# A change to a kernel

A Trainium2 kernel in raw Bass. Each change is traced through the code before it is run; then its result is given, and at the end why.

## The inputs

From the reference program:

~~~python
D_MODEL = 1024
BATCH = 1
SEQ = 1024
DEPTH = 1
DEC_BATCH = 8
DEC_SEQ = 16
PAST_LEN = 1024
CHUNK = 64
D_MIX = D_MODEL
D_ATTN = D_MIX // 2
D_POOL = D_MIX - D_ATTN
HEAD_DIM = 64
N_Q_HEADS = D_ATTN // HEAD_DIM
N_KV_HEADS = 2
Q_PER_KV = N_Q_HEADS // N_KV_HEADS
D_KV = N_KV_HEADS * HEAD_DIM
WINDOW = 128
WIN_CHUNKS = WINDOW // CHUNK
ROPE_THETA = 10000.0
POOL_WINDOWS = (2, 4, 8, 16)
N_POOL_GROUPS = len(POOL_WINDOWS)
POOL_GROUP = D_POOL // N_POOL_GROUPS
POOL_HIST = max(POOL_WINDOWS) - 1
D_IN = D_ATTN + 2 * D_KV + D_ATTN + D_POOL + D_POOL
LN_EPS = 1e-5
DN_ALPHA = (2 * DEPTH) ** 0.25
DN_BETA = (8 * DEPTH) ** -0.25
NEG_INF = -1e30
kernel_name = "hybrid_swa_sink_pool_streaming_step"
_drawn_inputs = setup_inputs
def setup_inputs(seed: int = 0) -> dict:
    key = jax.random.key(seed)
    ks = jax.random.split(key, 16)
    f32 = jnp.float32
    rows = min(WINDOW, PAST_LEN)
    nrm = lambda k, s, sc: jax.random.normal(k, s, f32) * sc
    w_in = nrm(ks[7], (DEPTH, D_MODEL, D_IN), D_MODEL ** -0.5)
    v0 = D_ATTN + D_KV
    w_in = w_in.at[:, :, v0:v0 + D_KV].multiply(DN_BETA)
    return {
        "x_prompt": nrm(ks[0], (BATCH, SEQ, D_MODEL), 1.0),
        "x_sample": nrm(ks[1], (DEC_BATCH, DEC_SEQ, D_MODEL), 1.0),
        "cache_k": nrm(ks[2], (DEPTH, DEC_BATCH, rows, N_KV_HEADS, HEAD_DIM), 1.0),
        "cache_v": nrm(ks[3], (DEPTH, DEC_BATCH, rows, N_KV_HEADS, HEAD_DIM), DN_BETA),
        "state_pool": nrm(ks[4], (DEPTH, DEC_BATCH, POOL_HIST, D_POOL), 1.0),
        "c_prompt": nrm(ks[5], (BATCH, D_MODEL), 1.0),
        "c_sample": nrm(ks[6], (DEC_BATCH, D_MODEL), 1.0),
        "w_ada": nrm(ks[8], (DEPTH, D_MODEL, 3 * D_MODEL), 0.5 * D_MODEL ** -0.5),
        "b_ada": nrm(ks[9], (DEPTH, 3 * D_MODEL), 0.02),
        "w_in": w_in,
        "attn_sinks": nrm(ks[10], (DEPTH, N_Q_HEADS), 0.5),
        "w_pool": nrm(ks[11], (DEPTH, N_POOL_GROUPS, POOL_GROUP, POOL_GROUP), POOL_GROUP ** -0.5),
        "pool_scale": 1.0 + nrm(ks[12], (DEPTH, D_POOL), 0.1),
        "w_out": nrm(ks[13], (DEPTH, D_MIX, D_MODEL), DN_BETA * D_MIX ** -0.5),
        "ln_g": 1.0 + nrm(ks[14], (DEPTH, D_MODEL), 0.05),
        "ln_b": nrm(ks[15], (DEPTH, D_MODEL), 0.02),
    }
def setup_inputs(seed=0):
    import zlib
    import numpy as np
    out = dict(_drawn_inputs(seed))
    spreads = {}
    factors = {'state_pool': 5.01, 'attn_sinks': 8.0, 'pool_scale': 8.0, 'ln_b': 2.869}
    for name, (base, spread) in spreads.items():
        noise = np.random.default_rng([zlib.crc32(name.encode()), seed]).standard_normal(out[name].shape)
        drawn = base * np.exp(spread * noise) if base else spread * noise
        out[name] = __import__('jax').numpy.asarray(drawn.astype(out[name].dtype))
    for name, factor in factors.items():
        out[name] = (out[name] * factor).astype(out[name].dtype)
    return out
~~~

## The kernel

This version passes the check below. Parts that the changes do not touch are left out, as marked.

~~~python
import concourse.bass as bass
from concourse import mybir
import numpy as np
F32 = mybir.dt.float32
F32R = mybir.dt.float32r
ALU = mybir.AluOpType
ACT = mybir.ActivationFunctionType
AX = mybir.AxisListType
P = 128
D = 1024
SEQ = 1024
NSEQ = 8
LS = 16
TOK = SEQ + NSEQ * LS
KT = D // P
TILES = TOK // P
NCH = 3
CW = TOK // NCH
PW2 = SEQ - 2 * CW
HD = 64
QB = 64
NQ = 16
WIN = 128
# ... lines 24 to 27 left out
EPS = 1e-5
SCALE = HD ** -0.5
# ... lines 30 to 36 stand in the diff
GROUPS = [3, 2, 1, 0]
U_BLK = [10 + 2 * GROUPS.index(g) for g in range(4)]
# ... lines 39 to 45 stand in the diff
        units += [("k", 0, c), ("v", 0, c)]
    units += [("ga", j, c) for j in range(4) for c in range(NCH)]
# ... lines 48 to 62 left out
UNITS = unit_list()
NU = len(UNITS)
BLOCK_OF = {"k": [K_BLK], "v": [V_BLK], "ga": GA_BLK, "q": Q_BLK, "u": U_BLK, "gp": GP_BLK}
def block_of(n):
    kind, j, _ = UNITS[n]
    return BLOCK_OF[kind][j] if kind in BLOCK_OF else None
LAST_UNIT = {block_of(n): n for n in range(NU) if block_of(n) is not None}
FIRST_UNIT = {block_of(n): n for n in reversed(range(NU)) if block_of(n) is not None}
LAST_PROJ = max(LAST_UNIT.values())
FREED_BY_ACT = ("v", "u", "r")
def freed_count(n):
    act = UNITS[n][0] in FREED_BY_ACT
    return act, sum((UNITS[m][0] in FREED_BY_ACT) == act for m in range(n + 1))
def count(kinds, n):
    return sum(UNITS[m][0] in kinds for m in range(n + 1))
def unit_index(kind, j, c):
    return UNITS.index((kind, j, c))
# ... lines 80 to 90 stand in the diff
    nk = min(i + 1, 3) * QB
    return min(nk, WIN), max(nk - WIN, 0)
# ... lines 93 to 95 left out
NEW = WIN - QB
OUTPUTS = [(t, 512 * half, 512) for t in range(TILES) for half in range(2)]
OUTPUTS[-1:] = [(TILES - 1, 512, 256), (TILES - 1, 768, 256)]
# ... lines 99 to 105 stand in the diff
                histT, ln_g, ln_b, ident_d, sel_d, ebc_d, brow_d, cos_d, sin_d,
                y_out, kT_out, vT_out, upT_out, usT_out, kcT_out, vc_out):
    top = [nc.sbuf_base + 31 & ~31]
    def place(name, shape, dt=F32, at=None):
        size = 4
        for s in shape[1:]:
            size *= s
        if at is None:
            at = top[0]
            top[0] = (at + size + 31) & ~31
        return nc.alloc_sbuf_tensor_at(name, shape, dt, offset=at)
    def region(size):
        at = top[0]
        top[0] = (at + size + 31) & ~31
        return at
    r_h = region(2 * KT * TOK * 4)
    h_hi = place("h_hi", [P, KT, TOK], F32R, at=r_h)
    h_lo = place("h_lo", [P, KT, TOK], F32R, at=r_h + KT * TOK * 4)
# ... lines 124 to 141 stand in the diff
    vT = place("vT", [P, TOK], at=r_p)
# ... lines 143 to 149 stand in the diff
    rt2 = place("rt2", [P, 2, CW], at=r_u + 2 * CW * 4)
    cosT = place("cosT", [P, TOK], at=r_u + 4 * CW * 4)
# ... lines 152 to 157 left out
    w_raw = place("w_raw", [P, RAW, KT, P])
# ... lines 159 to 168 left out
    w_hi = place("w_hi", [P, 2, KT, P], F32R, at=r_hl)
    w_lo = place("w_lo", [P, 2, KT, P], F32R, at=r_hl + 2 * KT * P * 4)
    m_hi = place("m_hi", [P, 2, KT, P], F32R, at=r_hl)
    m_lo = place("m_lo", [P, 2, KT, P], F32R, at=r_hl + 2 * KT * P * 4)
    part = place("part", [P, 2, 512])
# ... lines 174 to 176 left out
    ident = place("ident", [P, P])
# ... lines 178 to 181 left out
    cpad = place("cpad", [P, KT, 32])
    bT = place("bT", [P, 24])
    shT = place("shT", [P, KT, 9])
    s1T = place("s1T", [P, KT, 9])
# ... lines 186 to 195 left out
    rstd = place("rstd", [P, 2 * TILES])
    nmr = place("nmr", [P, 2 * TILES])
# ... lines 198 to 207 left out
    proj_ps = nc.alloc_psum_tensor("proj_ps", [P, 3, 512], F32)
    s_ps = nc.alloc_psum_tensor("s_ps", [P, 2, 512], F32)
    t_ps = nc.alloc_psum_tensor("t_ps", [P, 2, 512], F32)
    o_ps = nc.alloc_psum_tensor("o_ps", [P, 512], F32)
    sem = nc.alloc_semaphore
# ... lines 213 to 219 stand in the diff
    ld_hist = sem("ld_hist"); ld_ln = sem("ld_ln")
    ld_xf = [sem(f"ld_xf{i}") for i in range(2)]
    st_y = [sem(f"st_y{i}") for i in range(2)]
# ... lines 223 to 235 stand in the diff
        return slice(CW * c, CW * (c + 1))
# ... lines 237 to 243 stand in the diff
        def _(sp):
            sp.dma_start(cT[:], cT_d).then_inc(ld_c, 16)
# ... lines 246 to 265 stand in the diff
            def load_kv(p):
                pair = slice(2 * p, 2 * p + 2)
                sp.dma_start(Ks[:, p], kcT[pair].rearrange("s p t -> p s t")).then_inc(ld_kv[p], 16)
                sp.dma_start(Vs[:, p], vc[pair].rearrange("s p d -> p s d")).then_inc(ld_kv[p], 16)
# ... lines 270 to 278 left out
            def store_u(s):
                g = GROUPS[s]
# ... lines 281 to 318 stand in the diff
            load_w(6)
            load_w(7)
            load_w(8)
            sp.wait_ge(rope_done, NCH)
            sp.dma_start(kT_out, kT[:, SEQ - WIN:TOK]).then_inc(st_k, 16)
            sp.wait_ge(act_free, NCH)
            sp.dma_start(vT_out, vT[:, SEQ - WIN:TOK]).then_inc(st_v, 16)
# ... lines 326 to 352 left out
            sp.wait_ge(unit_done, LAST_PROJ + 1)
            sp.dma_start(lnG[:], ln_g.to_broadcast([P, D])).then_inc(ld_ln, 16)
# ... lines 355 to 361 stand in the diff
                sp.dma_start(xf[:, t % 2, :], x_all[t]).then_inc(ld_xf[t % 2], 16)
# ... lines 363 to 365 left out
            last = TILES - 1
# ... lines 367 to 377 left out
        def _(pe):
            def ada(a, slices=range(KT)):
                if a < 4:
                    w = wada[a]
                else:
                    w = wada_late
# ... lines 384 to 398 stand in the diff
                pe.wait_ge(ada_evac, a + 1)
                if a:
                    pe.wait_ge(mod_done, a)
# ... lines 402 to 428 stand in the diff
                    dd = sB if j % 2 == 0 else sA
                    mm = pe.matmul(bank[:, 0:CW], wp[:, j, :], dd[:, cols(c)], start=True, stop=True)
                elif kind == "r":
                    pe.wait_ge(ld_brow, 16)
                    mm = pe.matmul(bank[:], ebc[:, j, :], part[:, c, :], start=True, stop=True)
# ... lines 434 to 462 stand in the diff
                    if m < 4:
                        c = 4 * m + i
                        w = P if c < NQ - 1 else QB
                        mm = pe.transpose(t_ps[0:w, m % 2, P * i:P * (i + 1)], vT[:, QB * c:QB * c + w], ident[:])
                    else:
                        t0 = SEQ + LS * (4 * (m - 4) + i)
                        mm = pe.transpose(t_ps[0:NEW + LS, m % 2, P * i:P * (i + 1)], vT[:, t0 - NEW:t0 + LS], ident[:])
# ... lines 470 to 570 left out
            def output(ms, k):
                for m in ms:
# ... lines 573 to 576 left out
                    pe.matmul(o, m_hi[:, t % 2, k, :], wo_lo[:, k, w], start=False, stop=False)
# ... lines 578 to 612 stand in the diff
                for i in SLOTS.get(n, []):
                    slot(i)
            pe.wait_ge(mhi_done, 1)
            pe.wait_ge(mlo_v, 1)
            wait_bank(NU)
            wait_bank(NU + 1)
# ... lines 619 to 624 left out
            for m in range(2, len(OUTPUTS)):
# ... lines 626 to 631 left out
                else:
                    pe.wait_ge(g_done, m - 2)
# ... lines 634 to 637 left out
        @block.scalar
# ... lines 639 to 660 stand in the diff
                    act.wait_ge(unit_done, LAST_UNIT[b - 2] + 1)
                act.activation(w_hi[:, b % 2], w_raw[:, b % RAW], ACT.Copy).then_inc(whi_done, 1)
            def evac_unit(n):
                kind, j, c = UNITS[n]
# ... lines 665 to 719 left out
            def mixed_high(t):
                act.wait_ge(mix_done, 2 * t + 2 if t < TILES - 1 else NSTEP)
                act.wait_ge(dve_free, freed_count(unit_index("z", GROUPS[3], t // 3))[1])
                if t >= 2:
                    act.wait_ge(y_done, 2 * (t - 1))
                act.activation(m_hi[:, t % 2], mixed[:, :, P * t:P * (t + 1)], ACT.Copy).then_inc(mhi_done, 1)
# ... lines 726 to 761 stand in the diff
            after = {7: 4, 11: 5}
            for n in range(6, NU):
# ... lines 764 to 787 left out
        def _(dve):
            steps = [0]
            def link(ins):
                steps[0] += 1
                ins.then_inc(dve_step, 1)
                dve.wait_ge(dve_step, steps[0])
            def stats(t, src):
                b = t % 2
                dve.bn_stats(bnst[:, b, 0:6], src[:, 0:512])
                link(dve.bn_stats(bnst[:, b, 6:12], src[:, 512:1024]))
                mean_var(t)
            def mean_var(t, pieces=2):
                b = t % 2
                link(dve.bn_aggr(mv[:, b, :], bnst[:, b, 0:6 * pieces]))
# ... lines 802 to 850 stand in the diff
                if kind in ("v", "u", "r"):
                    return
                if kind in ("k", "q"):
# ... lines 854 to 870 left out
                    last = dve.tensor_tensor(qP[:, nq * c:nq * c + pw // QB, j, :], a, b, ALU.add)
                    if c == 2:
                        a, b = (x[:, r, pw:CW].rearrange("p (s t) -> p s t", t=LS) for x in (rt1, rt2))
                        last = dve.tensor_tensor(qS[:, :, j, :], a, b, ALU.add)
                    last.then_inc(rope_done, 1)
                elif kind in ("ga", "gp"):
# ... lines 877 to 884 stand in the diff
                    dve.wait_ge(unit_done, n + 1)
                    dve.wait_ge(dve_free, freed_count(unit_index("gp", j, c))[1])
                    dst = mixed[:, 4 + j, cols(c)]
                    dve.scalar_tensor_tensor(dst, src, psc2[:, j:j + 1], dst, ALU.mult, ALU.mult).then_inc(dve_free, 1)
# ... lines 889 to 964 left out
            dve.memset(mhalf[:], -0.5).then_inc(consts_v, 1)
            dve.wait_ge(thc_done, 1)
            dve.scalar_tensor_tensor(cpad[:, :, 0:9], thc[:], 1.0, cT[:], ALU.add, ALU.mult).then_inc(c_done, 1)
            for m in range(HIST):
                last = dve.memset(invc[:, m:m + 1], 1.0 / (m + 1))
            link(last)
# ... lines 971 to 1009 stand in the diff
                if n == 9:
# ... lines 1011 to 1014 left out
                kind, j, c = UNITS[n]
# ... lines 1016 to 1029 left out
            for m, (t, w0, n) in enumerate(OUTPUTS):
                row = 0 if t < TILES - 1 else 1
                w = slice(w0, w0 + n)
                r = yr[:, t % 2, w]
                dve.wait_ge(y_done, m + 1)
# ... lines 1035 to 1041 stand in the diff
                dve.wait_ge(g_done, m + 1)
                dve.wait_ge(ld_xf[t % 2], 16 * (t // 2 + 1))
                dve.scalar_tensor_tensor(r, xf[:, t % 2, w], ALPHA, r, ALU.mult, ALU.add).then_inc(r_done, 1)
                dve.wait_ge(r_done, m + 1)
                size = 512 if t < TILES - 1 else 256
                for c in range(w0 // size, (w0 + n) // size):
                    last = dve.bn_stats(bnst[:, (TILES + t) % 2, 6 * c:6 * c + 6], yr[:, t % 2, size * c:size * (c + 1)])
# ... lines 1049 to 1062 left out
        def _(pool):
            steps = [0]
            def link(ins):
                steps[0] += 1
                ins.then_inc(pool_step, 1)
                pool.wait_ge(pool_step, steps[0])
            def inv_std(t):
                pool.wait_ge(stats_done, t + 1)
                power = pool.tensor_tensor(rstd[:, t:t + 1], veps[:, t:t + 1], mhalf[:], ALU.pow)
                if t < TILES:
                    link(power)
                    power = pool.tensor_tensor(nmr[:, t:t + 1], nmu[:, t:t + 1], rstd[:, t:t + 1], ALU.mult)
                power.then_inc(rstd_done, 1)
# ... lines 1076 to 1086 stand in the diff
                    pool.wait_ge(rope_done, 15)
                    link(pool.memset(uext[:, 0:HIST], 0.0))
                pool.wait_ge(act_free, freed_count(unit_index("u", g, 1 + part))[1])
# ... lines 1090 to 1094 left out
                for m in range(g + 1):
# ... lines 1096 to 1098 left out
                    ins = pool.tensor_tensor(dst[:, a:b], src[:, a:b], src[:, a - lag:b - lag], ALU.add)
# ... lines 1100 to 1103 left out
                    ins.then_inc(sum_done, 1)
            pool.wait_ge(consts_v, 1)
# ... lines 1106 to 1122 stand in the diff
                w_low(b)
# ... lines 1124 to 1138 left out
def projection_columns():
    perm = head_dims()
    pair = [np.r_[HD * j:HD * (j + 1), HD * (4 + j):HD * (5 + j)] for j in range(4)]
    qpair = [np.r_[HD * j + perm, HD * (4 + j) + perm] for j in range(4)]
    k = 512 + np.r_[perm, HD + perm]
    v = 640 + np.arange(P)
# ... lines 1145 to 1150 stand in the diff
    inv = (10000.0 ** (-np.arange(half) / half)).astype(np.float32)
    ang = (inv[:, None] * pos[None, :]).astype(np.float64)
# ... lines 1153 to 1156 left out
    ident = np.eye(P, dtype=np.float32)
# ... lines 1158 to 1167 left out
def kernel(x_prompt, x_sample, cache_k, cache_v, state_pool, c_prompt, c_sample, w_ada, b_ada, w_in, attn_sinks, w_pool,
# ... lines 1169 to 1171 left out
    A = np.asarray
    cos, sin, ident, sel, ebc = tables()
# ... lines 1174 to 1178 left out
    pair = np.concatenate([np.r_[HD * j:HD * (j + 1), HD * (4 + j):HD * (5 + j)] for j in range(4)])
    arrays = {
# ... lines 1181 to 1187 stand in the diff
        "pscale_d": A(pool_scale)[0].reshape(4, P).T,
        "sinkp_d": np.repeat(sinks.reshape(4, 2).T, QB, axis=0),
        "sinks_d": np.tile(np.repeat(sinks.reshape(2, 4).T, LS, axis=0), (2, 1)),
# ... lines 1191 to 1221 left out
~~~

## The check

Each version is built for the chip and then run in the instruction-level simulator with its race detector on. The run must end, and the outputs must be finite and agree with the reference within bounds. A version can fail by a data race, a semaphore race, a deadlock, NaN or inf, wrong values, a read of memory that it has not written, or a refusal by the build. The simulator fills memory that was never written with NaN and refuses most reads of bytes that still belong to an earlier tile.

## Change 1, to the kernel above

~~~diff
--- before.py
+++ after.py
@@ -30,7 +30,6 @@
 UE = HIST + SEQ
 UW = UE + NSEQ * (HIST + LS)
 UB = (UW + 7) // 8 * 8
-ADA = [0, 2, 1, 3, 4, 5]
 K_BLK, V_BLK = 0, 1
 GA_BLK = [2, 3, 4, 5]
 Q_BLK = [6, 7, 8, 9]
@@ -39,7 +38,7 @@
 GP_BLK = [11 + 2 * GROUPS.index(g) for g in range(4)]
 NBLK = 18
 RAW = 4
-XS = 6
+HX = 5
 def unit_list():
     units = []
     for c in range(NCH):
@@ -80,11 +79,15 @@
 GATES = [n for n in range(NU) if UNITS[n][0] in ("ga", "gp")]
 PLACES = [n for n in range(28, LAST_PROJ) if block_of(n) is not None] + [NU - 1] + [NU + m for m in range(1, 2 * TILES)]
 SLOTS = {PLACES[4 * s // 3]: [s] for s in range(NSTEP + 2)}
-H_ORDER = [(c, g) for pair in ((0, 1), (2, 3)) for c in range(2) for g in pair] + [(2, g) for g in range(4)]
-POOL_LOW = [(0, 0), (0, 2), (1, 2), (2, 0), (2, 2)]
-EARLY = 3
-def low_count(c, g):
-    return sum((x in POOL_LOW) == ((c, g) in POOL_LOW) for x in H_ORDER[:H_ORDER.index((c, g)) + 1])
+T_ORDER = [("p", c, k) for c in range(2) for k in range(4)] + [("p", c, k) for a in (4, 6) for c in range(2) for k in (a, a + 1)]
+T_ORDER += [("s", 2, 0)] + [("p", 2, k) for k in range(4)] + [("s", 2, 1)] + [("p", 2, k) for k in range(4, KT)]
+HI_ORDER = T_ORDER[:16] + [T_ORDER[m] for m in (17, 16, 18, 19, 20, 22, 21, 23, 24, 25)]
+LOW_ORDER = [x for x in T_ORDER if x[0] == "p"]
+SPARE_UNIT = 2
+BANK_BEFORE = {5: 3, 6: 0}
+DVE_LOW = 3
+def hi_count(x):
+    return HI_ORDER.index(x) + 1
 def keys_of(i):
     if i >= NQ:
         return WIN, LS
@@ -99,7 +102,7 @@
 POOL_WO = (3, 4)
 def wo_low_count(k):
     same = sum((x in POOL_WO) == (k in POOL_WO) for x in range(k + 1))
-    return NBLK + same if k in POOL_WO else same
+    return NBLK - DVE_LOW + same if k in POOL_WO else same
 def seconds(i):
     return sum(keys_of(s)[1] > 0 for s in range(i + 1))
 def hybrid_step(nc, x_all, cT_d, bT_d, w_ada, w_in, w_out, w_pool, pscale_d, sinkp_d, sinks_d, kcT, vc, kc_tail, vc_tail,
@@ -124,18 +127,18 @@
     wo_hi = place("wo_hi", [P, KT, D], F32R, at=r_h)
     wo_lo = place("wo_lo", [P, KT, D], F32R, at=r_h + KT * TOK * 4)
     r_mx = region(KT * TOK * 4)
-    xnT = place("xnT", [P, KT, TOK], at=r_mx)
+    xs = place("xs", [P, TILES, D], at=r_mx)
     mixed = place("mixed", [P, KT, TOK], at=r_mx)
     r_q = region(4 * TOK * 4)
     qP = place("qP", [P, NQ, 4, QB], at=r_q)
     qS = place("qS", [P, NSEQ, 4, LS], at=r_q + NQ * 4 * QB * 4)
-    xs = place("xs", [P, XS, D], at=r_q)
     wada_late = place("wada_late", [P, KT, 512], at=r_q)
     wada = [place(f"wada{i}", [P, KT, 512], at=r_h + o * TOK * 4) for i, o in enumerate((0, KT, KT // 2, KT + KT // 2))]
-    r_a = top[0]
+    r_v = top[0]
     Vc = place("Vc", [P, NQ, P])
+    hx = place("hx", [P, HX, CW], at=r_v)
+    assert HX * CW <= (NQ - 1) * P
     r_p = top[0]
-    assert r_q + XS * D * 4 <= r_p
     Pb = place("Pb", [P, 2, 4, 192])
     PT1 = place("PT1", [P, 512])
     PT2 = place("PT2", [P, 512])
@@ -143,7 +146,9 @@
     r_k = top[0]
     kT = place("kT", [P, TOK])
     th = place("th", [P, 2, CW])
+    r_ks = top[0]
     Ks = place("Ks", [P, NSP, 2, WIN])
+    hs = place("hs", [P, 2, KT // 2, P], at=r_ks)
     Vs = place("Vs", [P, NSP, 2, P])
     r_u = region(3 * UB * 4)
     rt1 = place("rt1", [P, 2, CW], at=r_u)
@@ -213,7 +218,7 @@
     ld_c = sem("ld_c"); ld_id = sem("ld_id"); ld_small = sem("ld_small"); ld_cs = sem("ld_cs"); ld_brow = sem("ld_brow")
     ld_ada = [[sem(f"ld_ada{i}_{h}") for h in range(2)] for i in range(4)]
     ld_late = sem("ld_late")
-    ld_x = [sem(f"ld_x{i}") for i in range(XS)]
+    ld_x = [sem(f"ld_x{i}") for i in range(TILES)]
     ld_w = [sem(f"ld_w{i}") for i in range(RAW)]
     ld_wo = [sem(f"ld_wo{k}") for k in range(KT)]
     ld_kv = [sem(f"ld_kv{i}") for i in range(NSP)]
@@ -223,13 +228,13 @@
     st_u = sem("st_u"); st_misc = sem("st_misc"); st_k = sem("st_k"); st_v = sem("st_v")
     ada_done = sem("ada_done"); sel_done = sem("sel_done"); xt_done = sem("xt_done"); unit_done = sem("unit_done")
     vt_done = sem("vt_done"); s_done = sem("s_done"); t_done = sem("t_done"); pv_done = sem("pv_done"); y_done = sem("y_done")
-    thc_done = sem("thc_done"); xn_done = sem("xn_done"); ada_evac = sem("ada_evac"); xte_hi = sem("xte_hi")
+    thc_done = sem("thc_done"); xn_done = sem("xn_done"); ada_evac = sem("ada_evac"); hs_done = sem("hs_done")
     hhi_done = sem("hhi_done"); whi_done = sem("whi_done"); act_free = sem("act_free"); th_done = sem("th_done")
     exp_done = sem("exp_done"); es_done = sem("es_done"); pt1_done = sem("pt1_done"); mhi_done = sem("mhi_done")
-    dve_step = sem("dve_step"); c_done = sem("c_done"); stats_done = sem("stats_done"); xte_lo = sem("xte_lo"); mod_done = sem("mod_done")
+    dve_step = sem("dve_step"); c_done = sem("c_done"); stats_done = sem("stats_done"); mod_done = sem("mod_done")
     hx_done = sem("hx_done"); hlo_v = sem("hlo_v"); dve_free = sem("dve_free"); rope_done = sem("rope_done")
     d_done = sem("d_done"); max_done = sem("max_done"); p_done = sem("p_done"); pt2_done = sem("pt2_done"); mix_done = sem("mix_done")
-    vte_done = sem("vte_done"); mlo_v = sem("mlo_v"); mlo_p = sem("mlo_p"); r_done = sem("r_done"); g_done = sem("g_done"); wlo_v = sem("wlo_v"); consts_v = sem("consts_v")
+    vte_done = sem("vte_done"); mlo_v = sem("mlo_v"); mlo_p = sem("mlo_p"); r_done = sem("r_done"); g_done = sem("g_done"); wlo_v = sem("wlo_v"); wlo_e = sem("wlo_e"); consts_v = sem("consts_v")
     pool_step = sem("pool_step"); rstd_done = sem("rstd_done"); wlo_done = sem("wlo_done"); hlo_p = sem("hlo_p"); sum_done = sem("sum_done")
     yb_done = sem("yb_done")
     def cols(c):
@@ -237,7 +242,12 @@
     def w_out_raw(k):
         return wo_raw[:, (NBLK + k) % RAW, :] if k < RAW else wo_rest[:, k - RAW, :]
     def unit_bank(n):
-        return s_ps[:, 0, :] if n == EARLY else proj_ps[:, n % 3, :]
+        return s_ps[:, 0, :] if n == SPARE_UNIT else proj_ps[:, 2 if n == SPARE_UNIT + 1 else n % 3, :]
+    def w_low_done(eng, b):
+        if b < DVE_LOW:
+            eng.wait_ge(wlo_e, b + 1)
+        else:
+            eng.wait_ge(wlo_done, b - DVE_LOW + 1)
     block = nc.Block()
     with block as block:
         @block.sync
@@ -246,20 +256,18 @@
             def load_ada(a):
                 for h in range(2):
                     k = slice(KT // 2 * h, KT // 2 * (h + 1))
-                    sp.dma_start(wada[a][:, k, :], w_ada[ADA[a]][:, k, :]).then_inc(ld_ada[a][h], 16)
+                    sp.dma_start(wada[a][:, k, :], w_ada[a][:, k, :]).then_inc(ld_ada[a][h], 16)
             def load_x(t):
-                if t >= XS:
-                    sp.wait_ge(xt_done, 2 * (t - XS + 1))
-                sp.dma_start(xs[:, t % XS, :], x_all[t]).then_inc(ld_x[t % XS], 16)
+                sp.dma_start(xs[:, t, :], x_all[t]).then_inc(ld_x[t], 16)
             def load_w(b):
                 if b >= RAW:
                     sp.wait_ge(whi_done, b - RAW + 1)
-                    sp.wait_ge(wlo_done, b - RAW + 1)
+                    w_low_done(sp, b - RAW)
                 sp.dma_start(w_raw[:, b % RAW], w_in[b]).then_inc(ld_w[b % RAW], 16)
             def load_w_out(k):
                 if k < RAW:
                     sp.wait_ge(whi_done, NBLK + k - RAW + 1)
-                    sp.wait_ge(wlo_done, NBLK + k - RAW + 1)
+                    w_low_done(sp, NBLK + k - RAW)
                 elif k == RAW:
                     sp.wait_ge(s_done, NQ)
                 sp.dma_start(w_out_raw(k), w_out[k]).then_inc(ld_wo[k], 16)
@@ -281,38 +289,37 @@
                 sp.wait_ge(act_free, freed_count(unit_index("u", g, NCH - 1))[1])
                 sp.dma_start(upT_out[g], uext[:, UE - HIST:UE]).then_inc(st_u, 16)
                 sp.dma_start(usT_out[g], samples_u()[:, :, LS:HIST + LS]).then_inc(st_u, 16)
-            load_ada(0)
             load_x(0)
+            load_x(1)
+            load_x(2)
             sp.dma_start(ident[:], ident_d).then_inc(ld_id, 16)
             sp.dma_start(sel[:], sel_d).then_inc(ld_id, 16)
             sp.dma_start(bT[:], bT_d).then_inc(ld_id, 16)
-            load_x(1)
-            load_x(2)
-            load_ada(1)
+            load_ada(0)
             load_w(0)
             load_w(1)
+            load_ada(1)
             load_x(3)
             load_x(4)
             load_x(5)
+            load_ada(2)
+            load_ada(3)
             load_x(6)
             load_x(7)
             load_x(8)
-            load_ada(2)
-            load_ada(3)
+            load_w(2)
             sp.dma_start(cosT[:], cos_d).then_inc(ld_cs, 16)
             sp.dma_start(sinT[:], sin_d).then_inc(ld_cs, 16)
-            load_w(2)
+            load_w(3)
             sp.dma_start(ebc[:], ebc_d).then_inc(ld_small, 16)
             sp.dma_start(wp[:], w_pool).then_inc(ld_small, 16)
             sp.dma_start(psc[:], pscale_d).then_inc(ld_small, 16)
             sp.dma_start(skp[:], sinkp_d).then_inc(ld_small, 16)
             sp.dma_start(sks[:], sinks_d).then_inc(ld_small, 16)
-            load_w(3)
-            sp.wait_ge(xt_done, 2 * TILES)
-            sp.dma_start(wada_late[:], w_ada[ADA[4]]).then_inc(ld_late, 16)
+            sp.dma_start(wada_late[:], w_ada[4]).then_inc(ld_late, 16)
             load_w(4)
             sp.wait_ge(ada_done, 5)
-            sp.dma_start(wada_late[:], w_ada[ADA[5]]).then_inc(ld_late, 16)
+            sp.dma_start(wada_late[:], w_ada[5]).then_inc(ld_late, 16)
             load_w(5)
             sp.wait_ge(ada_evac, 6)
             sp.dma_start(part[9:10, :, :], brow_d).then_inc(ld_brow, 16)
@@ -355,7 +362,7 @@
             sp.dma_start(lnB[:], ln_b.to_broadcast([P, D])).then_inc(ld_ln, 16)
             sp.wait_ge(whi_done, NBLK + KT)
             sp.wait_ge(wlo_v, KT - len(POOL_WO))
-            sp.wait_ge(wlo_done, NBLK + len(POOL_WO))
+            w_low_done(sp, NBLK + len(POOL_WO) - 1)
             for t in range(TILES):
                 if t >= 2:
                     sp.wait_ge(r_done, 2 * (t - 1))
@@ -384,15 +391,18 @@
                     pe.wait_ge(ld_late, 16 * (a - 3))
                 if a == 0:
                     pe.wait_ge(c_done, 1)
-                if a >= 2:
-                    pe.wait_ge(ada_evac, a - 1)
-                if a == 4:
-                    pe.wait_ge(act_free, freed_count(EARLY)[1])
+                if 1 <= a < 4:
+                    pe.wait_ge(ada_evac, a)
+                elif a == 4:
+                    pe.wait_ge(dve_free, freed_count(SPARE_UNIT)[1])
+                elif a == 5:
+                    pe.wait_ge(ada_evac, 4)
+                b = a % 2 if a >= 4 else 1
                 for k in slices:
                     if a < 4 and k % (KT // 2) == 0:
                         pe.wait_ge(ld_ada[a][k // (KT // 2)], 16)
                     g = 32 * (k % 4)
-                    mm = pe.matmul(s_ps[g:g + 32, a % 2, :], cpad[:, k, :], w[:, k, :], start=(k < 4), stop=(k >= 4), tile_position=(0, g))
+                    mm = pe.matmul(s_ps[g:g + 32, b, :], cpad[:, k, :], w[:, k, :], start=(k < 4), stop=(k >= 4), tile_position=(0, g))
                 if slices[-1] == KT - 1:
                     mm.then_inc(ada_done, 1)
             def select(a):
@@ -402,27 +412,62 @@
                 for m in range(4):
                     mm = pe.matmul(o_ps[:, 9 * m:9 * m + 9], part[:, a % 2, P * m:P * (m + 1)], sel[:], start=True, stop=True)
                 mm.then_inc(sel_done, 1)
-            def x_transpose(t):
-                pe.wait_ge(xn_done, t + 1)
-                if t == 0:
-                    pe.wait_ge(ld_id, 48)
-                for h in range(2):
-                    if t:
-                        pe.wait_ge(xte_hi if h else xte_lo, t)
-                    for k in range(4):
-                        mm = pe.transpose(t_ps[:, h, P * k:P * (k + 1)], xs[:, t % XS, P * (4 * h + k):P * (4 * h + k + 1)], ident[:])
+            def x_transpose(*taus):
+                for tau in taus:
+                    kind, c, k = T_ORDER[tau]
+                    b = tau % 2
+                    if tau == 0:
+                        pe.wait_ge(ld_id, 48)
+                    if tau >= 2:
+                        pe.wait_ge(hx_done, tau - 1)
+                        if T_ORDER[tau - 2][0] == "p":
+                            pe.wait_ge(hhi_done, hi_count(T_ORDER[tau - 2]))
+                    if kind == "s":
+                        pe.wait_ge(xn_done, TILES)
+                        for i in range(4):
+                            m = 4 * k + i
+                            mm = pe.transpose(t_ps[:, b, P * i:P * (i + 1)], xs[:, TILES - 1, P * m:P * (m + 1)], ident[:])
+                    else:
+                        for t in range(3 * c, min(3 * c + 3, TILES - 1)):
+                            pe.wait_ge(xn_done, t + 1)
+                            i = t - 3 * c
+                            mm = pe.transpose(t_ps[:, b, P * i:P * (i + 1)], xs[:, t, P * k:P * (k + 1)], ident[:])
                     mm.then_inc(xt_done, 1)
             def wait_bank(n):
-                if n == EARLY:
-                    pe.wait_ge(ada_evac, 3)
-                elif n >= 3:
-                    act, v = freed_count(n - 3 if n != EARLY + 3 else 0)
+                if n >= 4:
+                    act, v = freed_count(BANK_BEFORE.get(n, n - 3))
                     pe.wait_ge(act_free if act else dve_free, v)
-            def unit(n, slices=range(KT)):
+            def weights_ready(b):
+                pe.wait_ge(whi_done, b + 1)
+                w_low_done(pe, b)
+            def first_unit(n, slices, taus=()):
                 kind, j, c = UNITS[n]
                 bank = unit_bank(n)
+                b = block_of(n)
+                w = b % 2
+                taus = list(taus)
                 if slices[0] == 0:
                     wait_bank(n)
+                    weights_ready(b)
+                for k in slices:
+                    if c == 2 and k % 4 == 0:
+                        pe.wait_ge(hhi_done, hi_count(("s", 2, k // 4)))
+                    pe.wait_ge(hhi_done, hi_count(("p", c, k)))
+                    pe.matmul(bank[:, 0:CW], w_hi[:, w, k, :], h_hi[:, k, cols(c)], start=(k == 0), stop=False)
+                    pe.matmul(bank[:, 0:CW], w_lo[:, w, k, :], h_hi[:, k, cols(c)], start=False, stop=False)
+                    if taus:
+                        x_transpose(taus.pop(0))
+                for k in slices:
+                    pe.wait_ge(hlo_p, LOW_ORDER.index(("p", c, k)) + 1)
+                    if c == 2:
+                        pe.wait_ge(hlo_v, k // 4 + 1)
+                    mm = pe.matmul(bank[:, 0:CW], w_hi[:, w, k, :], h_lo[:, k, cols(c)], start=False, stop=(k == KT - 1))
+                if slices[-1] == KT - 1:
+                    mm.then_inc(unit_done, 1)
+            def unit(n):
+                kind, j, c = UNITS[n]
+                bank = unit_bank(n)
+                wait_bank(n)
                 if kind == "z":
                     pe.wait_ge(d_done, GROUPS.index(j) + 1)
                     pe.wait_ge(ld_small, 80)
@@ -434,29 +479,20 @@
                 else:
                     b = block_of(n)
                     w = b % 2
-                    if n == FIRST_UNIT[b] and slices[0] == 0:
-                        pe.wait_ge(whi_done, b + 1)
-                        pe.wait_ge(wlo_done, b + 1)
-                    if kind == "k":
-                        for k in slices:
-                            if k % 2 == 0:
-                                pe.wait_ge(hhi_done, H_ORDER.index((c, k // 2)) + 1)
-                            pe.matmul(bank[:, 0:CW], w_hi[:, w, k, :], h_hi[:, k, cols(c)], start=(k == 0), stop=False)
-                            pe.matmul(bank[:, 0:CW], w_lo[:, w, k, :], h_hi[:, k, cols(c)], start=False, stop=False)
-                        for k in slices:
-                            if k % 2 == 0:
-                                pe.wait_ge(hlo_p if (c, k // 2) in POOL_LOW else hlo_v, low_count(c, k // 2))
-                            mm = pe.matmul(bank[:, 0:CW], w_hi[:, w, k, :], h_lo[:, k, cols(c)], start=False, stop=(k == KT - 1))
-                    else:
-                        for k in slices:
-                            hi, lo = h_hi[:, k, cols(c)], h_lo[:, k, cols(c)]
-                            pe.matmul(bank[:, 0:CW], w_hi[:, w, k, :], hi, start=(k == 0), stop=False)
-                            pe.matmul(bank[:, 0:CW], w_hi[:, w, k, :], lo, start=False, stop=False)
-                            mm = pe.matmul(bank[:, 0:CW], w_lo[:, w, k, :], hi, start=False, stop=(k == KT - 1))
-                if slices[-1] == KT - 1:
-                    mm.then_inc(unit_done, 1)
+                    if n == FIRST_UNIT[b]:
+                        weights_ready(b)
+                    for k in range(KT):
+                        hi, lo = h_hi[:, k, cols(c)], h_lo[:, k, cols(c)]
+                        pe.matmul(bank[:, 0:CW], w_hi[:, w, k, :], hi, start=(k == 0), stop=False)
+                        pe.matmul(bank[:, 0:CW], w_hi[:, w, k, :], lo, start=False, stop=False)
+                        mm = pe.matmul(bank[:, 0:CW], w_lo[:, w, k, :], hi, start=False, stop=(k == KT - 1))
+                mm.then_inc(unit_done, 1)
             def v_transposes(m):
-                pe.wait_ge(vte_done, m - 1) if m >= 2 else pe.wait_ge(xte_hi if m else xte_lo, TILES)
+                if m >= 2:
+                    pe.wait_ge(vte_done, m - 1)
+                else:
+                    pe.wait_ge(hx_done, len(T_ORDER))
+                    pe.wait_ge(hhi_done, len(HI_ORDER))
                 if m == 0:
                     pe.wait_ge(act_free, NCH)
                 for i in range(4):
@@ -578,35 +614,37 @@
                     mm = pe.matmul(o, m_lo[:, t % 2, k, :], wo_hi[:, k, w], start=False, stop=(k == KT - 1))
                     if k == KT - 1:
                         mm.then_inc(y_done, 1)
-            low, high = range(KT // 2), range(KT // 2, KT)
+            x_transpose(0, 1)
             ada(0)
-            x_transpose(0)
-            x_transpose(1)
-            ada(1, low)
-            x_transpose(2)
-            ada(1, high)
             select(0)
+            first_unit(0, (0, 1), (2, 3))
+            first_unit(1, (0, 1))
+            ada(1)
             select(1)
-            unit(0, low)
-            x_transpose(3)
-            unit(1, low)
-            x_transpose(4)
-            x_transpose(5)
+            first_unit(0, (2, 3))
+            first_unit(1, (2, 3))
             ada(2)
-            x_transpose(6)
+            x_transpose(4, 5)
             select(2)
-            ada(3, low)
-            unit(2, low)
-            ada(3, high)
-            x_transpose(7)
+            first_unit(2, (0, 1, 2, 3), (6, 7))
+            ada(3)
+            first_unit(3, (0, 1), (8, 9))
             select(3)
-            x_transpose(8)
-            unit(3, low)
-            for n in range(4):
-                unit(n, high)
+            first_unit(3, (2, 3))
+            first_unit(0, (4, 5), (10,))
+            first_unit(1, (4, 5), (11,))
+            first_unit(2, (4, 5), (12,))
+            first_unit(3, (4, 5), (13,))
+            first_unit(0, (6, 7), (14,))
+            first_unit(1, (6, 7), (15,))
+            first_unit(2, (6, 7), (16,))
+            first_unit(3, (6, 7), (17,))
+            x_transpose(18)
+            first_unit(4, range(KT), range(19, len(T_ORDER)))
+            first_unit(5, range(KT))
             after = {6: [(v_transposes, 0), (v_transposes, 1)], 7: [(ada, 4), (v_transposes, 2), (v_transposes, 3)],
                      8: [(v_transposes, 4), (v_transposes, 5)], 11: [(ada, 5)]}
-            for n in range(4, NU):
+            for n in range(6, NU):
                 unit(n)
                 for f, a in after.get(n, []):
                     f(a)
@@ -639,22 +677,26 @@
         def _(act):
             def normalise(t):
                 act.wait_ge(rstd_done, t + 1)
-                act.activation(xs[:, t % XS, :], xs[:, t % XS, :], ACT.Identity, bias=nmr[:, t:t + 1], scale=rstd[:, t:t + 1]).then_inc(xn_done, 1)
+                act.activation(xs[:, t, :], xs[:, t, :], ACT.Identity, bias=nmr[:, t:t + 1], scale=rstd[:, t:t + 1]).then_inc(xn_done, 1)
             def evac_ada(a):
                 act.wait_ge(ada_done, a + 1)
                 if a >= 2:
                     act.wait_ge(sel_done, min(a - 1, 4))
-                act.activation(part[:, a % 2, :], s_ps[:, a % 2, :], ACT.Identity, scale=0.5).then_inc(ada_evac, 1)
-            def evac_xt(t):
-                if 3 <= t < 6:
-                    act.wait_ge(xt_done, 2 * t + 1)
-                    act.activation(xnT[:, 0:4, P * t:P * (t + 1)], t_ps[:, 0, :].rearrange("p (k t) -> p k t", t=P), ACT.Copy).then_inc(xte_lo, 1)
-                act.wait_ge(xt_done, 2 * t + 2)
-                act.activation(xnT[:, 4:8, P * t:P * (t + 1)], t_ps[:, 1, :].rearrange("p (k t) -> p k t", t=P), ACT.Copy).then_inc(xte_hi, 1)
-            def h_high(c, groups=range(4)):
-                for g in groups:
-                    act.wait_ge(hx_done, H_ORDER.index((c, g)) + 1)
-                    act.activation(h_hi[:, 2 * g:2 * g + 2, cols(c)], xnT[:, 2 * g:2 * g + 2, cols(c)], ACT.Copy).then_inc(hhi_done, 1)
+                b = a % 2 if a >= 4 else 1
+                act.activation(part[:, a % 2, :], s_ps[:, b, :], ACT.Identity, scale=0.5).then_inc(ada_evac, 1)
+            def h_high(*which):
+                for m in which:
+                    kind, c, k = HI_ORDER[m]
+                    tau = T_ORDER.index(HI_ORDER[m])
+                    if kind == "s":
+                        act.wait_ge(hs_done, k + 1)
+                        act.activation(h_hi[:, 4 * k:4 * k + 4, SEQ:TOK], hs[:, k], ACT.Copy).then_inc(hhi_done, 1)
+                    else:
+                        pw = CW if c < 2 else PW2
+                        act.wait_ge(xt_done, tau + 1)
+                        act.wait_ge(mod_done, k // 2 + 1)
+                        act.activation(h_hi[:, k, CW * c:CW * c + pw], t_ps[:, tau % 2, 0:pw], ACT.Identity, bias=shT[:, k, 0:1],
+                                       scale=s1T[:, k, 0:1]).then_inc(hhi_done, 1)
             def w_high(b):
                 act.wait_ge(ld_w[b % RAW], 16 * (b // RAW + 1))
                 if b >= 2:
@@ -726,36 +768,30 @@
             act.wait_ge(ld_c, 16)
             act.activation(thc[:], cT[:], ACT.Tanh, scale=0.5).then_inc(thc_done, 1)
             normalise(0)
+            normalise(1)
+            normalise(2)
             evac_ada(0)
-            normalise(1)
-            evac_xt(0)
-            normalise(2)
-            evac_xt(1)
-            evac_xt(2)
             w_high(0)
+            h_high(0, 1)
             w_high(1)
             evac_ada(1)
-            h_high(0, (0, 1))
+            h_high(2, 3)
             normalise(3)
             normalise(4)
-            evac_xt(3)
             normalise(5)
-            evac_xt(4)
+            evac_ada(2)
+            h_high(4, 5, 6, 7)
+            evac_ada(3)
             normalise(6)
-            evac_xt(5)
-            evac_ada(2)
+            h_high(8, 9)
             normalise(7)
-            h_high(1, (0, 1))
-            evac_xt(6)
+            h_high(10)
             normalise(8)
-            evac_ada(3)
-            evac_xt(7)
-            evac_xt(8)
-            h_high(0, (2, 3))
-            h_high(1, (2, 3))
+            h_high(11, 12, 13, 14, 15)
             evac_unit(1)
-            h_high(2)
+            h_high(*range(16, 21))
             evac_unit(3)
+            h_high(*range(21, len(HI_ORDER)))
             w_high(2)
             evac_unit(5)
             w_high(3)
@@ -802,49 +838,46 @@
                 dve.tensor_scalar(nmu[:, t:t + 1], mv[:, b, 0:1], -1.0, None, ALU.mult)
                 dve.tensor_scalar(veps[:, t:t + 1], mv[:, b, 1:2], EPS, None, ALU.add).then_inc(stats_done, 1)
             def x_stats(t):
-                dve.wait_ge(ld_x[t % XS], 16 * (t // XS + 1))
-                stats(t, xs[:, t % XS, :])
+                dve.wait_ge(ld_x[t], 16)
+                stats(t, xs[:, t, :])
             def w_low(b):
                 dve.wait_ge(whi_done, b + 1)
-                dve.tensor_tensor(w_lo[:, b % 2], w_raw[:, b % RAW], w_hi[:, b % 2].bitcast(F32), ALU.subtract).then_inc(wlo_done, 1)
-            def evac_xt(t):
-                dve.wait_ge(xt_done, 2 * t + 1)
-                dve.tensor_copy(xnT[:, 0:4, P * t:P * (t + 1)], t_ps[:, 0, :].rearrange("p (k t) -> p k t", t=P)).then_inc(xte_lo, 1)
+                dve.tensor_tensor(w_lo[:, b % 2], w_raw[:, b % RAW], w_hi[:, b % 2].bitcast(F32), ALU.subtract).then_inc(wlo_e, 1)
             def modulation(a):
                 dve.wait_ge(sel_done, a + 1)
                 if a == 0:
                     dve.wait_ge(ld_id, 48)
-                ci = ADA[a]
-                dst = shT if ci < 2 else s1T
-                k0 = 4 * (ci % 2)
-                dve.scalar_tensor_tensor(dst[:, k0:k0 + 4, :], o_ps[:, 0:36].rearrange("p (k s) -> p k s", s=9), 0.0 if ci < 2 else 1.0,
-                                         bT[:, 4 * ci:4 * ci + 4].unsqueeze(2).to_broadcast([P, 4, 9]), ALU.add, ALU.add).then_inc(mod_done, 1)
-            def h_ops(c, groups=range(4)):
-                dve.wait_ge(mod_done, groups[-1] + 1)
-                tiles = 3 * c + 3 if c < 2 else TILES - 1
-                dve.wait_ge(xte_hi, tiles)
-                dve.wait_ge(xte_lo, tiles)
-                pw = CW if c < 2 else PW2
-                for g in groups:
-                    for k in (2 * g, 2 * g + 1):
-                        x = xnT[:, k, CW * c:CW * c + pw]
-                        last = dve.tensor_scalar(x, x, s1T[:, k, 0:1], shT[:, k, 0:1], ALU.mult, ALU.add)
-                    if c < 2:
-                        last.then_inc(hx_done, 1)
-                if c == 2:
-                    link(last)
-            def h_samples(half):
-                dve.wait_ge(xte_hi, TILES)
-                dve.wait_ge(xte_lo, TILES)
-                ks = slice(KT // 2 * half, KT // 2 * (half + 1))
-                v = xnT[:, ks, SEQ:TOK].rearrange("p k (s t) -> p k s t", t=LS)
-                link(dve.tensor_tensor(v, v, s1T[:, ks, 1:9].unsqueeze(3).to_broadcast([P, KT // 2, NSEQ, LS]), ALU.mult))
-                dve.tensor_tensor(v, v, shT[:, ks, 1:9].unsqueeze(3).to_broadcast([P, KT // 2, NSEQ, LS]), ALU.add).then_inc(hx_done, 2)
-            def h_low(c, groups):
-                for g in groups:
-                    dve.wait_ge(hhi_done, H_ORDER.index((c, g)) + 1)
-                    w = slice(2 * g, 2 * g + 2)
-                    dve.tensor_tensor(h_lo[:, w, cols(c)], xnT[:, w, cols(c)], h_hi[:, w, cols(c)].bitcast(F32), ALU.subtract).then_inc(hlo_v, 1)
+                ks = slice(2 * a, 2 * a + 2)
+                sums = o_ps[:, 0:36].rearrange("p (k s) -> p k s", s=9)
+                for m, (dst, one) in enumerate(((shT, 0.0), (s1T, 1.0))):
+                    bias = bT[:, KT * m + 2 * a:KT * m + 2 * a + 2].unsqueeze(2).to_broadcast([P, 2, 9])
+                    last = dve.scalar_tensor_tensor(dst[:, ks, :], sums[:, 2 * m:2 * m + 2, :], one, bias, ALU.add, ALU.add)
+                last.then_inc(mod_done, 1)
+            def h_full(*taus):
+                for tau in taus:
+                    kind, c, k = T_ORDER[tau]
+                    b = tau % 2
+                    if kind == "s":
+                        ks = slice(4 * k, 4 * k + 4)
+                        dve.wait_ge(mod_done, 2 * k + 2)
+                        dve.wait_ge(xt_done, tau + 1)
+                        v = hs[:, k].rearrange("p k (s t) -> p k s t", t=LS)
+                        x = t_ps[:, b, :].rearrange("p (k s t) -> p k s t", k=4, t=LS)
+                        dve.tensor_tensor(v, x, s1T[:, ks, 1:9].unsqueeze(3).to_broadcast([P, 4, NSEQ, LS]), ALU.mult).then_inc(hx_done, 1)
+                        dve.wait_ge(hx_done, tau + 1)
+                        dve.tensor_tensor(v, v, shT[:, ks, 1:9].unsqueeze(3).to_broadcast([P, 4, NSEQ, LS]), ALU.add).then_inc(hs_done, 1)
+                        continue
+                    i = LOW_ORDER.index(T_ORDER[tau])
+                    pw = CW if c < 2 else PW2
+                    if i >= HX:
+                        dve.wait_ge(hlo_p, i - HX + 1)
+                    dve.wait_ge(mod_done, k // 2 + 1)
+                    dve.wait_ge(xt_done, tau + 1)
+                    dve.tensor_scalar(hx[:, i % HX, 0:pw], t_ps[:, b, 0:pw], s1T[:, k, 0:1], shT[:, k, 0:1], ALU.mult, ALU.add).then_inc(hx_done, 1)
+            def samples_low(half):
+                dve.wait_ge(hhi_done, hi_count(("s", 2, half)))
+                ks = slice(4 * half, 4 * half + 4)
+                dve.tensor_tensor(h_lo[:, ks, SEQ:TOK], hs[:, half], h_hi[:, ks, SEQ:TOK].bitcast(F32), ALU.subtract).then_inc(hlo_v, 1)
             def evac_unit(n):
                 kind, j, c = UNITS[n]
                 src = unit_bank(n)[:, 0:CW]
@@ -877,8 +910,7 @@
                     i = count(("ga", "gp"), n) - 1
                     dve.wait_ge(th_done, i + 1)
                     if n == FIRST_UNIT[GA_BLK[0]]:
-                        dve.wait_ge(hlo_p, len(POOL_LOW))
-                        dve.wait_ge(hhi_done, 12)
+                        dve.wait_ge(xt_done, len(T_ORDER))
                     dst = mixed[:, j if kind == "ga" else 4 + j, cols(c)]
                     dve.scalar_tensor_tensor(dst, th[:, i % 2, :], 1.0, src, ALU.add, ALU.mult).then_inc(dve_free, 1)
                 else:
@@ -971,39 +1003,32 @@
             x_stats(0)
             x_stats(1)
             x_stats(2)
-            evac_xt(0)
-            evac_xt(1)
-            evac_xt(2)
+            modulation(0)
             w_low(0)
-            modulation(0)
+            h_full(0, 1)
             w_low(1)
+            x_stats(3)
             modulation(1)
-            h_ops(0, (0, 1))
-            x_stats(3)
-            h_low(0, (1,))
+            h_full(2, 3)
             x_stats(4)
             x_stats(5)
+            h_full(4)
+            modulation(2)
+            h_full(5, 6, 7)
             x_stats(6)
+            h_full(8)
             x_stats(7)
+            h_full(9)
+            modulation(3)
             x_stats(8)
-            h_ops(1, (0, 1))
-            modulation(2)
-            h_low(1, (0, 1))
-            evac_xt(6)
-            evac_xt(7)
-            modulation(3)
-            h_ops(0, (2, 3))
-            evac_xt(8)
-            h_ops(1, (2, 3))
-            h_low(0, (3,))
-            h_ops(2, (0, 1))
-            h_low(1, (3,))
-            h_samples(0)
-            h_ops(2, (2, 3))
-            h_samples(1)
+            h_full(*range(10, 19))
+            samples_low(0)
+            h_full(19, 20, 21, 22, 23)
+            samples_low(1)
+            h_full(24, 25)
             evac_unit(0)
-            h_low(2, (1, 3))
             evac_unit(2)
+            w_low(2)
             evac_unit(4)
             after = {6: [0, 1], 7: [2, 3], 8: [4, 5]}
             for n in range(6, NU):
@@ -1035,7 +1060,7 @@
                 if m == 0:
                     dve.wait_ge(act_free, freed_count(unit_index("r", 1, 1))[1])
                     dve.wait_ge(whi_done, NBLK + KT)
-                    dve.wait_ge(wlo_done, NBLK + len(POOL_WO))
+                    w_low_done(dve, NBLK + len(POOL_WO) - 1)
                 if t >= 2 and w0 == 0:
                     dve.wait_ge(st_y[t % 2], 16 * (t // 2))
                 dve.tensor_tensor(r, proj_ps[:, (NU + m) % 3, 0:n], gateB[:, row, w], ALU.mult).then_inc(g_done, 1)
@@ -1076,11 +1101,15 @@
             def w_low(b):
                 pool.wait_ge(whi_done, b + 1)
                 pool.tensor_tensor(w_lo[:, b % 2], w_raw[:, b % RAW], w_hi[:, b % 2].bitcast(F32), ALU.subtract).then_inc(wlo_done, 1)
-            def h_low(c, groups):
-                for g in groups:
-                    pool.wait_ge(hhi_done, H_ORDER.index((c, g)) + 1)
-                    w = slice(2 * g, 2 * g + 2)
-                    pool.tensor_tensor(h_lo[:, w, cols(c)], xnT[:, w, cols(c)], h_hi[:, w, cols(c)].bitcast(F32), ALU.subtract).then_inc(hlo_p, 1)
+            def h_low(*which):
+                for i in which:
+                    x = LOW_ORDER[i]
+                    _, c, k = x
+                    pw = CW if c < 2 else PW2
+                    w = slice(CW * c, CW * c + pw)
+                    pool.wait_ge(hx_done, T_ORDER.index(x) + 1)
+                    pool.wait_ge(hhi_done, hi_count(x))
+                    pool.tensor_tensor(h_lo[:, k, w], hx[:, i % HX, 0:pw], h_hi[:, k, w].bitcast(F32), ALU.subtract).then_inc(hlo_p, 1)
             def window_sums(s, part):
                 g = GROUPS[s]
                 if s == 0 and part == 0:
@@ -1106,17 +1135,19 @@
             inv_std(0)
             inv_std(1)
             inv_std(2)
-            h_low(0, (0,))
+            h_low(0, 1)
             inv_std(3)
+            h_low(2, 3)
             inv_std(4)
             inv_std(5)
+            h_low(4, 5, 6, 7)
             inv_std(6)
+            h_low(8)
             inv_std(7)
+            h_low(9)
             inv_std(8)
-            h_low(0, (2,))
-            h_low(1, (2,))
-            h_low(2, (0, 2))
-            for b in range(2, NBLK):
+            h_low(*range(10, len(LOW_ORDER)))
+            for b in range(DVE_LOW, NBLK):
                 s = (b - 12) // 2 if b < NBLK - 1 else 3
                 if b >= 12 and (b % 2 == 0):
                     window_sums(s, 0)
@@ -1145,6 +1176,8 @@
     ga = [768 + p for p in pair]
     pooled = [a for g in GROUPS for a in (1280 + P * g + np.arange(P), 1792 + P * g + np.arange(P))]
     return np.concatenate([k, v, *ga, *qpair, *pooled])
+def modulation_columns():
+    return np.concatenate([np.r_[256 * a:256 * (a + 1), D + 256 * a:D + 256 * (a + 1)] for a in range(4)] + [np.arange(2 * D, 3 * D)])
 def tables():
     pos = np.concatenate([np.arange(SEQ), np.tile(1024 + np.arange(LS), NSEQ)]).astype(np.float32)
     half = HD // 2
@@ -1181,7 +1214,7 @@
         "x_all": np.concatenate([A(x_prompt)[0], A(x_sample).reshape(-1, D)], 0).reshape(TILES, P, D),
         "cT_d": c_all.T.reshape(KT, P, 9).transpose(1, 0, 2),
         "bT_d": A(b_ada)[0].reshape(24, P).T,
-        "w_ada": A(w_ada)[0].reshape(KT, P, 6, 512).transpose(2, 1, 0, 3),
+        "w_ada": A(w_ada)[0][:, modulation_columns()].reshape(KT, P, 6, 512).transpose(2, 1, 0, 3),
         "w_in": A(w_in)[0][:, projection_columns()].reshape(KT, P, NBLK, P).transpose(2, 1, 0, 3),
         "w_out": A(w_out)[0][np.r_[pair, 512:1024]].reshape(KT, P, D),
         "w_pool": A(w_pool)[0].transpose(1, 0, 2),
~~~

### Trace

1. Hunks in order.
- Constants: `ADA` and `XS` go, `HX = 5` comes.
- Orders: `T_ORDER`, `HI_ORDER`, `LOW_ORDER`, `SPARE_UNIT`, `BANK_BEFORE` and `DVE_LOW = 3` replace `H_ORDER`, `POOL_LOW` and `EARLY`. `wo_low_count` shifts by 3.
- Placement: `xs` moves to `r_mx`, `xnT` goes, `hx` overlays `Vc`, `hs` overlays `Ks`. The `wada` line is context only.
- Semaphores: `hs_done` and `wlo_e` are added, `xte_hi` and `xte_lo` go, there are nine `ld_x`.
- Sync queue: the loads are reordered and the wait ahead of the first `wada_late` load goes.
- PE: `ada` (now `s_ps` bank 1 for a<4), `x_transpose`, `wait_bank`, `first_unit`, `unit`, `v_transposes` and the schedule.
- ACT: `normalise`, `evac_ada`, `h_high`. DVE: `w_low`, `modulation`, `h_full`, `samples_low`. Pool: `h_low`, and `w_low` from block 3.
- Host: `w_ada` columns are permuted.

2. Sizes. `xs` holds 9·1024 = 9216 floats, equal to `KT*TOK` = 8·1152. `hx` holds 5·384 = 1920 = 15·128, inside `Vc`. `wada_late` holds 4096 floats in a region of 4608. All fit.

3. Host columns against `modulation`. Piece a holds shift columns 256a to 256a+255, then the scale columns. `sums[:, 2*m:2*m+2]` takes blocks 0,1 for shift and 2,3 for scale, and `bT` is indexed at `KT*m + 2*a`. These agree.

4. Projection banks. Unit 2 uses `s_ps` bank 0 and unit 3 uses `proj_ps` bank 2. Unit 4 (bank 1) waits for unit 1, unit 5 (bank 2) for unit 3, unit 6 (bank 0) for unit 0. `ada(4)` returns to `s_ps` bank 0 after `freed_count(SPARE_UNIT)`. Closed.

5. Low-weight counts. DVE does blocks 0 to 2 on `wlo_e`, Pool does 3 to 17 on `wlo_done`, 15 increments. `w_low_done(sp, 19)` asks for 17 = 15 + 2 from `POOL_WO`. Closed.

6. Does the early schedule lock up? PE runs `x_transpose(0, 1)`, which needs `xn_done` 3, and ACT normalises 0 to 2 first. Then `ada(0)` and `select(0)` feed `modulation(0)`. `first_unit(0, (0, 1), (2, 3))` needs `hhi_done` 1, 2 and `hlo_p` 1, 2, which ACT and Pool supply from tau 0 and 1. Transposing tau 2 needs `hx_done` 1 and `hhi_done` 1. DVE supplies `w_low(1)` before unit 1. Only then does `ada(1)` run. No cycle in this stretch.

7. `hx` reuse. The write for index i=5 waits `hlo_p` 1, the end of the reader of slot 0. The part of `Vc` under `hx` is written after v transposes that follow unit 5 on PE, and unit 5 waits `hlo_p` 24. For `hs` under `Ks`, the calls of `load_kv` are left out, so no finding rests there.

8. Now the staging buffers, which still lie under the h tensors. Offsets `(0, KT, KT // 2, KT + KT // 2)` times `TOK*4` put `wada[0]` on `h_hi` k 0–3, `wada[1]` on `h_lo` k 0–3, `wada[2]` on `h_hi` k 4–7, `wada[3]` on `h_lo` k 4–7. Each is 4096 floats of a 4608-float half.
Is each one consumed before its h rows are written?
- `wada[0]`: `h_high(0, 1)` waits `mod_done` 1, which follows `sel_done` 1, `ada_evac` 1 and `ada_done` 1. Ordered.
- `wada[2]`: tau 8 waits `mod_done` 3, which follows `ada(2)`. Ordered.
- `wada[3]`: Pool writes `h_lo` k 4 after `hx_done` 9, so after `xt_done` 9. PE issues transpose 8 inside `first_unit(3, (0, 1), (8, 9))`, after `ada(3)`. The Trainium skill's tensor-engine page says matmuls complete in program order, and a transpose is a matmul. Ordered.
- `wada[1]`: followed next.

9. `h_low(0, 1)` on Pool writes `h_lo[:, 0, 0:384]` and `h_lo[:, 1, 0:384]`, floats 0–383 and 1152–1535 of `h_lo`. It waits only `hx_done` and `hhi_done`, which need `mod_done` 1. In `wada[1]` these are parts of k=0 and of k=2 (floats 1024–1535).
The DMA that fills them is `load_ada(1)`, first half (k 0–3), signalled on `ld_ada[1][0]`. The only printed wait on it is in `ada(1)` on PE.
Does any chain take that wait ahead of the Pool write? PE reaches `ada(1)` after `first_unit(0, (0, 1))`, whose low loop waits `hlo_p` 1 and 2. The Pool writes therefore always precede the wait. `mod_done` 1 descends only from `ada(0)`. The loads of `w_raw` waited for by then, `load_w(0)` and `load_w(1)`, are issued ahead of `load_ada(1)` on the sync queue, so they do not show it complete.
So the DMA write and the Pool write of the same SBUF bytes are unordered. Whichever lands last is also harmful: if Pool does, `ada(1)` multiplies by h residuals and the modulation of k 2, 3 is wrong; if the DMA does, unit 0 may read raw `w_ada` as `h_lo`. The former `h_low` sat behind a modulation wait of 2 for its first groups; that protection is gone.

10. PSUM. For tau 0, ACT's `h_high` reads `t_ps[:, tau % 2, 0:pw]` with waits `xt_done`, `mod_done`, and DVE's `h_full` reads the same bank with the same waits. Neither waits for the other. The skill's PSUM page counts two engines reading one bank and quadrant at once as a collision, reads against reads included. This is a second unordered pair, repeated for every "p" tau.

11. Reads of `hs` by ACT wait `hs_done`, and the second sample multiply-add waits its own `hx_done`. `samples_low` waits `hi_count` for its half. These close.

12. Ranking. The step 9 overlap is unordered on every schedule and is met near the start, before `ada(1)`. The step 10 bank sharing is also a conflict of the same class and may be met about as early. Wrong values would follow from step 9, but the race detector should object before outputs are compared. Forecast: a data race, most likely `load_ada(1)` against Pool's first `h_low`, or the shared `t_ps` bank.

Verdict before the run: it fails with a data race (chance of passing: 6 in 100).

### Result

The version read memory that it had not written, or went out of bounds.

~~~text
RuntimeError: Attempt to read data for sbuf tensor wada1_59 (id: 16) accessed memory that's potentially conflicting with
  - h_lo_50 (line 119, 
~~~

## Trying a fix

Step 9 found it: `wada1` starts at `KT * TOK * 4` in `r_h`, the bytes of `h_lo` k 0–3, and Pool's `h_low(0, 1)` writes there before `ada(1)` reads. The cut message names that pair. `wada[1]` needs bytes idle until `ada(1)`; `r_q`, vacated by `xs`, supplies them.

~~~diff
--- before.py
+++ after.py
@@ -134,5 +134,5 @@
     qS = place("qS", [P, NSEQ, 4, LS], at=r_q + NQ * 4 * QB * 4)
     wada_late = place("wada_late", [P, KT, 512], at=r_q)
-    wada = [place(f"wada{i}", [P, KT, 512], at=r_h + o * TOK * 4) for i, o in enumerate((0, KT, KT // 2, KT + KT // 2))]
+    wada = [place(f"wada{i}", [P, KT, 512], at=r_q if i == 1 else r_h + o * TOK * 4) for i, o in enumerate((0, KT, KT // 2, KT + KT // 2))]
     r_v = top[0]
     Vc = place("Vc", [P, NQ, P])
@@ -317,4 +317,5 @@
             sp.dma_start(skp[:], sinkp_d).then_inc(ld_small, 16)
             sp.dma_start(sks[:], sinks_d).then_inc(ld_small, 16)
+            sp.wait_ge(ada_done, 2)
             sp.dma_start(wada_late[:], w_ada[4]).then_inc(ld_late, 16)
             load_w(4)
~~~

`wada[1]` takes 4096 of the 4608 floats of `r_q`, and no printed line writes there before `wada_late`. That load now waits for `ada_done` 2, so `ada(1)` has finished reading; everything `ada(1)` needs is loaded earlier on the sync queue, so no cycle arises. The other three pieces are consumed before their h rows are written. Left are the shared `t_ps` reads of step 10, should the check count two reads, and left-out uses of `Ks`. Chance of passing: 77 in 100.

The patched version failed with a data race.

~~~text
PsumBankConflict: PSUM bank conflict (core 0): DVE READ(t_ps) and the earlier Activation READ(t_ps) both use PSUM bank 5, partitions 0-31, and nothing orders them: the earlier instruction is Activation instruction #7 and engine DVE is only synchronized with Activation instructions through #6. Two engines may not access one 2048-byte PSUM bank within the same 32-partition quadrant at the same time, reads included and whether or not their bytes overlap (here partitions 0-127 on Activation and 0-127 on DVE): the bank is one single-ported RAM per partition and the hardware does not arbitrate. On trn2 the NEFF runs to completion and NRT reports TRAINIUM_NC_ERROR_TYPE_PSUM_COLLISION (NRT_EXEC_COMPLETED_WITH_ERR, code 1004), a colliding read can return corrupted data and a colliding Activation or DVE write is mostly dropped; measured for every pairing of a PE write, an Activation read or write and a DVE read or write in one block, clean across quadrants and across banks. Order the two with a semaphore wait, or put them on different banks. (neuron-cc's scheduler fences such pairs, in a pass 
~~~

### A second try, on top of the first

The first fault is gone: the refused read of `wada1` no longer appears, and the fault of step 10, which it hid, now shows. The message, cut at its end, puts `t_ps` bank 5 under an Activation read, instruction #7, and a DVE read that knows Activation only through #6. Change 1 made both read one transpose: `h_high` takes `t_ps[:, tau % 2, 0:pw]` after `xt_done` and `mod_done`, and `h_full` reads the same bank after the same two waits. Reads collide too. One must follow the other for every "p" tau. DVE runs taus in order and counts each in `hx_done`, while `HI_ORDER` swaps some, so ACT waiting for `hx_done` at `tau + 1` is the simple order. The "s" branch reads `hs` and needs nothing.

~~~diff
--- before.py
+++ after.py
@@ -696,4 +696,5 @@
                         pw = CW if c < 2 else PW2
                         act.wait_ge(xt_done, tau + 1)
+                        act.wait_ge(hx_done, tau + 1)
                         act.wait_ge(mod_done, k // 2 + 1)
                         act.activation(h_hi[:, k, CW * c:CW * c + pw], t_ps[:, tau % 2, 0:pw], ACT.Identity, bias=shT[:, k, 0:1],
~~~

ACT now reads each bank after DVE has finished with it, and PE already waits for both readers before the transpose two places later. The new edge should not close a cycle: `h_full` for a tau waits for `hlo_p` of an index five lower, and both swaps in `HI_ORDER` ask only for taus that DVE handles before `samples_low`. The risk is a further hidden conflict, such as `hs` under `Ks` or one in left-out lines. Chance of passing: 80 in 100.

The patched version passed the check.

The run confirms the one new placement and the two new waits together; the patched version was not run on a chip. The patch cures the second fault. It gives up the overlap of the ACT and DVE reads of one transpose; reads of the two different `t_ps` banks may still overlap. `h_high` could instead copy `hx` after `hx_done`, leaving DVE the bank's sole reader. The first patch's two lines were not tested apart.

## Why change 1 failed

The first fault falls to the check's rule: bytes must not be read through a tile another has replaced. Before the change `h_ops(0, (0, 1))` waited `mod_done` 2, so `ada(1)` had finished.

The second falls to the PSUM rule of step 10; earlier, `evac_xt` shared no tile's bank between engines.

A chip would be harmed by the first too: `ada(1)` multiplies residuals, or `h_lo` holds raw weights.

The trace in hindsight. Step 9 found the right bytes, tiles and missing order; its arithmetic recounts correctly. The false part is the forecast in step 12 and the verdict drawn from it: they foresee a data race from the unordered writes or the shared bank and leave out the refused read.

The line of step 9 "The Pool writes therefore always precede the wait" already put `ada(1)`'s read after `h_lo` took those bytes. Had the DMA landed after Pool's write it would have taken them back, and the next read of those bytes through `h_lo` would have been the one refused. The check lists that refusal separately, so a refused read was to be expected in either landing order.

Step 10 was right: the run after the first patch reported the two reads of `t_ps` as a conflict. The first run stopped on the refused read and its message named no such pair, which did not clear them.

To carry over. When a write is moved earlier in a schedule, check that whatever is staged in the same bytes has landed and has been read for the last time before that write. If a semaphore chain puts the overwrite before the read, forecast the tile refusal ahead of a race. When two engines access one PSUM bank in the same 32-partition quadrant, reads included, order the accesses or put them on different banks.
